# A change to a kernel

A Trainium2 kernel in raw Bass for eight cores. Each change is traced through the code before it is run; then its result is given, and at the end why.

## The reference

~~~python
import jax, jax.numpy as jnp
from jax import lax
import numpy as np
D_MODEL = 1024
BATCH = 8
SEQ = 2048
DEPTH = 1
DEC_BATCH = 128
DEC_SEQ = 1
PAST_LEN = 16384
PAGE_SIZE = 128
N_META = 16
POOL_WIDTH = D_MODEL // 2
POOL_WINDOWS = (2, 4, 8, 16)
POOL_GROUPS = len(POOL_WINDOWS)
POOL_GROUP = POOL_WIDTH // POOL_GROUPS
POOL_MAXW = max(POOL_WINDOWS)
POOL_BUF = POOL_MAXW - 1
HG_HEADS = 4
HG_WIDTH = D_MODEL // 2
HG_DK = 128
HG_DV = HG_WIDTH // HG_HEADS
HG_KTOT = HG_HEADS * HG_DK
HG_CHUNK = 64
D_FF = 4 * D_MODEL
EPS = 1e-6
SPLITS = (POOL_WIDTH, HG_KTOT, HG_KTOT, HG_WIDTH, HG_WIDTH, D_MODEL, D_MODEL)
N_IN = sum(SPLITS)
kernel_name = 'hybrid_pool_hgrn2_meta_decoder_step'
def _rmsnorm(x, g):
    xf = x.astype(jnp.float32)
    y = xf * lax.rsqrt(jnp.mean(xf * xf, axis=-1, keepdims=True) + EPS) * g.astype(jnp.float32)
    return y.astype(x.dtype)
def _pool_mix(u, pos):
    L = u.shape[1]
    cs = jnp.pad(jnp.cumsum(u, axis=1), ((0, 0), (POOL_MAXW, 0), (0, 0)))
    outs = []
    for gi, w in enumerate(POOL_WINDOWS):
        sl = slice(gi * POOL_GROUP, (gi + 1) * POOL_GROUP)
        wsum = cs[:, POOL_MAXW:, sl] - cs[:, POOL_MAXW - w:POOL_MAXW - w + L, sl]
        cnt = jnp.minimum(pos + 1, w).astype(jnp.float32)
        outs.append(wsum / cnt[None, :, None])
    return jnp.concatenate(outs, axis=-1) - u
def _hgrn_chunk(S0, q, k, v, g):
    C = q.shape[1]
    G = jnp.cumsum(g, axis=1)
    causal = jnp.tril(jnp.ones((C, C), dtype=bool))[None, :, :, None, None]
    diff = G[:, :, None] - G[:, None, :]
    decay = jnp.exp(jnp.where(causal, diff, -jnp.inf))
    A = jnp.einsum('bthk,btshk,bshk->bhts', q, decay, k)
    o = jnp.einsum('bhts,bshv->bthv', A, v) + jnp.einsum('bthk,bhkv->bthv', q * jnp.exp(G), S0)
    G_last = G[:, -1]
    S = jnp.exp(G_last)[..., None] * S0 + jnp.einsum('bshk,bshv->bhkv', k * jnp.exp(G_last[:, None] - G), v)
    return S, o
def _hgrn_scan(S0, q, k, v, g):
    B, L = q.shape[:2]
    n = L // HG_CHUNK
    def blk(a):
        return a.reshape(B, n, HG_CHUNK, *a.shape[2:]).swapaxes(0, 1)
    def step(S, inp):
        return _hgrn_chunk(S, *inp)
    S, o = lax.scan(step, S0, (blk(q), blk(k), blk(v), blk(g)))
    return S, o.swapaxes(0, 1).reshape(B, L, *o.shape[3:])
def _layer(x, pool_prev, S0, start_pos, prompt, lb, g_mix, w_in, w_pool, pool_scale,
           g_onorm, w_a, w_b, w_out, g_mlp, w_up, w_down):
    B, L, _ = x.shape
    f32 = jnp.float32
    h = _rmsnorm(x, g_mix)
    z = h @ w_in
    offs = [int(o) for o in np.cumsum(SPLITS)[:-1]]
    u, q, f, v, og, ga, gb = jnp.split(z, offs, axis=-1)
    u32 = u.astype(f32)
    if pool_prev is None:
        u_cat = u32
        pos = start_pos + jnp.arange(L)
    else:
        u_cat = jnp.concatenate([pool_prev.astype(f32), u32], axis=1)
        pos = start_pos - POOL_BUF + jnp.arange(POOL_BUF + L)
    pooled = _pool_mix(u_cat, pos)[:, -L:].reshape(B, L, POOL_GROUPS, POOL_GROUP)
    new_pool = u_cat[:, -POOL_BUF:].astype(x.dtype)
    ya = jnp.einsum('blgc,gcd->blgd', pooled, w_pool.astype(f32)).reshape(B, L, POOL_WIDTH)
    ya = (ya * pool_scale.astype(f32)).astype(x.dtype) @ w_a
    qh = jax.nn.silu(q.astype(f32)).reshape(B, L, HG_HEADS, HG_DK)
    fg = lb + (1.0 - lb) * jax.nn.sigmoid(f.astype(f32))
    kh = (1.0 - fg).reshape(B, L, HG_HEADS, HG_DK)
    gh = jnp.log(fg).reshape(B, L, HG_HEADS, HG_DK)
    vh = v.astype(f32).reshape(B, L, HG_HEADS, HG_DV)
    S0 = S0.astype(f32)
    if prompt:
        S, o_meta = _hgrn_chunk(S0, qh[:, :N_META], kh[:, :N_META], vh[:, :N_META], gh[:, :N_META])
        S, o_real = _hgrn_scan(S, qh[:, N_META:], kh[:, N_META:], vh[:, N_META:], gh[:, N_META:])
        o = jnp.concatenate([o_meta, o_real], axis=1)
    else:
        S, o = _hgrn_chunk(S0, qh, kh, vh, gh)
    o = _rmsnorm(o, g_onorm) * jax.nn.silu(og.astype(f32)).reshape(B, L, HG_HEADS, HG_DV)
    yb = o.reshape(B, L, HG_WIDTH).astype(x.dtype) @ w_b
    m = jax.nn.sigmoid(ga) * ya + jax.nn.sigmoid(gb) * yb
    x = x + m @ w_out
    h2 = _rmsnorm(x, g_mlp)
    x = x + jnp.square(jax.nn.relu(h2 @ w_up)) @ w_down
    return x, new_pool, S.astype(x.dtype)
def setup_inputs(seed: int = 0) -> dict:
    key = jax.random.key(seed)
    ks = jax.random.split(key, 20)
    nrm = jax.random.normal
    f32 = jnp.float32
    return {
        'x_prompt': nrm(ks[0], (BATCH, SEQ, D_MODEL), f32),
        'x_sample': nrm(ks[1], (DEC_BATCH, DEC_SEQ, D_MODEL), f32),
        'state_pool': nrm(ks[2], (DEPTH, DEC_BATCH, POOL_BUF, POOL_WIDTH), f32) * 0.5,
        'state_hgrn': nrm(ks[3], (DEPTH, DEC_BATCH, HG_HEADS, HG_DK, HG_DV), f32) * 0.5,
        'meta_tokens': nrm(ks[4], (N_META, D_MODEL), f32),
        'g_mix': 1.0 + 0.02 * nrm(ks[5], (DEPTH, D_MODEL), f32),
        'w_in': nrm(ks[6], (DEPTH, D_MODEL, N_IN), f32) * D_MODEL ** -0.5,
        'w_pool': nrm(ks[7], (DEPTH, POOL_GROUPS, POOL_GROUP, POOL_GROUP), f32) * POOL_GROUP ** -0.5,
        'pool_scale': 1.0 + 0.02 * nrm(ks[8], (DEPTH, POOL_WIDTH), f32),
        'hgrn_lb_logits': 0.5 * nrm(ks[9], (DEPTH + 1, HG_KTOT), f32),
        'g_onorm': 1.0 + 0.02 * nrm(ks[10], (DEPTH, HG_DV), f32),
        'w_a': nrm(ks[11], (DEPTH, POOL_WIDTH, D_MODEL), f32) * POOL_WIDTH ** -0.5,
        'w_b': nrm(ks[12], (DEPTH, HG_WIDTH, D_MODEL), f32) * HG_WIDTH ** -0.5,
        'w_out': nrm(ks[13], (DEPTH, D_MODEL, D_MODEL), f32) * D_MODEL ** -0.5,
        'g_mlp': 1.0 + 0.02 * nrm(ks[14], (DEPTH, D_MODEL), f32),
        'w_up': nrm(ks[15], (DEPTH, D_MODEL, D_FF), f32) * D_MODEL ** -0.5,
        'w_down': nrm(ks[16], (DEPTH, D_FF, D_MODEL), f32) * D_FF ** -0.5,
        'g_final': 1.0 + 0.02 * nrm(ks[17], (D_MODEL,), f32),
    }
def reference(x_prompt, x_sample, state_pool, state_hgrn, meta_tokens, g_mix, w_in, w_pool,
              pool_scale, hgrn_lb_logits, g_onorm, w_a, w_b, w_out, g_mlp, w_up, w_down, g_final):
    B = x_prompt.shape[0]
    lb_all = jnp.cumsum(jax.nn.softmax(hgrn_lb_logits.astype(jnp.float32), axis=0), axis=0)
    meta = jnp.broadcast_to(meta_tokens[None].astype(x_prompt.dtype), (B, N_META, D_MODEL))
    xp = jnp.concatenate([meta, x_prompt], axis=1)
    xs = x_sample
    pool_p, hgrn_p, pool_s, hgrn_s = [], [], [], []
    for l in range(DEPTH):
        params = (lb_all[l], g_mix[l], w_in[l], w_pool[l], pool_scale[l], g_onorm[l],
                  w_a[l], w_b[l], w_out[l], g_mlp[l], w_up[l], w_down[l])
        S_init = jnp.zeros((B, HG_HEADS, HG_DK, HG_DV), jnp.float32)
        xp, pp, sp = _layer(xp, None, S_init, 0, True, *params)
        xs, ps, ss = _layer(xs, state_pool[l], state_hgrn[l], PAST_LEN, False, *params)
        pool_p.append(pp)
        hgrn_p.append(sp)
        pool_s.append(ps)
        hgrn_s.append(ss)
    y_prompt = _rmsnorm(xp, g_final)[:, N_META:]
    y_sample = _rmsnorm(xs, g_final)
    new_pool_prompt = jnp.stack(pool_p)
    new_hgrn_prompt = jnp.stack(hgrn_p)
    new_pool_sample = jnp.stack(pool_s)
    new_hgrn_sample = jnp.stack(hgrn_s)
    return (y_prompt, y_sample, new_pool_prompt, new_hgrn_prompt, new_pool_sample, new_hgrn_sample)
~~~

## The kernel

This version passes the check below. Parts that the changes do not touch are left out, as marked.

~~~python
from contextlib import ExitStack
import numpy as np
import concourse.bass as bass
import concourse.mybir as mybir
from concourse.bass_utils import run_bass_kernel_spmd
F32 = mybir.dt.float32
BF16 = mybir.dt.bfloat16
U32 = mybir.dt.uint32
AF = mybir.ActivationFunctionType
ALU = mybir.AluOpType
AXX = mybir.AxisListType.X
EPS = 1e-6
# ... lines 13 to 20 left out
SEMAPHORES = (
    "f_mm", "v_mm", "u_mm", "q_mm", "og_mm", "ga_mm", "ya_mm", "gb_mm", "yb_mm", "o_mm", "x_tr",
    "kt_tr", "A_mm", "U_mm", "O_mm", "ob_tr", "pool_mm", "row_tr", "fold_mm", "so_mm", "sos_tr",
    "up_mm", "down_mm", "ups_mm", "ups_tr",
    "lbs", "exs", "x_sq", "xn", "sf_", "ln_", "ex_", "uext", "q32", "sog", "sga", "sgb", "ktT", "osq", "obT", "h2c",
    "row", "scast", "sosT", "rt", "foldA", "d_yA", "d_sq1", "d_sq2",
    "const", "xn0", "hT", "hB", "scan", "dlt", "kt", "qt", "v_", "sgate", "pstep", "pooled", "hist", "plc", "us_", "plS", "Ev", "AT", "Tst",
    "Smb", "red", "ob", "ya", "t2", "oadd", "x_sqd", "h2g", "fold1", "fold", "foldb", "skv", "fin", "yas", "ybs",
# ... lines 29 to 42 left out
class Banks:
    def __init__(self):
# ... lines 45 to 47 left out
        self.home = {}
# ... lines 49 to 51 left out
    def one(self, unit, sem, value):
# ... lines 53 to 55 left out
        self.home[unit] = b
        return b, [was] if was else []
    def two(self, unit, sem, value):
# ... lines 59 to 64 left out
        self.home[unit] = b
        return b, was
def build_program():
# ... lines 68 to 95 left out
    with ExitStack() as es:
        arena = es.enter_context(nc.sbuf_tensor("arena", [128, TOTAL // 2], BF16))
        ps = es.enter_context(nc.psum_tensor("ps", [128, 8, 512], F32))
        S = {n: es.enter_context(nc.semaphore(n)) for n in SEMAPHORES}
# ... lines 100 to 144 left out
        ident_b = keep(128, BF16)
# ... lines 146 to 173 left out
        qt = view(o_qt, 4 * 544, BF16).rearrange("p (h n) -> p h n", h=4)
        o_kt = take(4 * 1088)
        kt = view(o_kt, 4 * 544, BF16).rearrange("p (h n) -> p h n", h=4)
        scast = [view(o_kt + 1024 * i, 512, BF16) for i in range(2)]
# ... lines 178 to 233 left out
        psT = ps[:, 7, :].bitcast(BF16).rearrange("p (k n) -> p k n", k=8)
# ... lines 235 to 241 left out
        banks = Banks()
# ... lines 243 to 248 left out
        def ti(g, t):
            return 5 if t < 0 else 4 * g + t + (2 if g else 1)
# ... lines 251 to 287 left out
        def _(h):
            def xt(g, t):
                rows = 32 if t < 0 else 128
                b = banks.home["xt", g, t] = 4 + (xi(g, t) - 1) % 4
# ... lines 292 to 301 left out
                for k in range(8):
                    i = h.transpose(out=o[:, k, 0:rows], in_=src[0:rows, k * 128:(k + 1) * 128], identity=ident_b[0:rows, 0:rows])
                i.then_inc(S["x_tr"], 1)
            def xt_next(g, t):
# ... lines 306 to 310 left out
                for k in range(8):
                    i = h.transpose(out=o[:, k, :], in_=xn[t % 2][:, k * 128:(k + 1) * 128], identity=ident_b)
# ... lines 313 to 329 left out
            def f_unit(g, m):
                if m == 0:
                    h.wait_ge(S["hT"], xi(g, 3))
                feature(("f", g, m), wf[m // 2], m % 2, g, S["f_mm"], S["sf_"], ci(g, m))
# ... lines 334 to 380 left out
            def v_unit(g, t):
                if g == 0 and t == 0:
                    h.wait_ge(Sw["v"], 16)
                tokens(("v", g, t), wblk[SLOT["v"]], g, t, S["v_mm"], S["v_"], ti(g, t))
            def og_unit(g, t):
                if g == 0 and t == 0:
                    h.wait_ge(Sw["og"], 16)
                tokens(("og", g, t), wblk[SLOT["og"]], g, t, S["og_mm"], S["sog"], ti(g, t))
# ... lines 389 to 431 left out
                    for j in range(4):
                        k = 4 * i2 + j
                        i = h.matmul(ps[quart(j), 6 + half, :], lhsT=mT[:, k, 512:528], rhs=wo[:, k, half * 512:(half + 1) * 512], start=(i2 == 0), stop=(i2 == 1))
                i.then_inc(S["o_mm"], 1)
            def o_unit(g, t, half):
                rows = 128
                b, free = banks.one(("o", g, t, half), S["oadd"], gi(g, 2 * t + half))
                for f in free:
                    h.wait_ge(*f)
                if g == 0 and t == 0 and half == 0:
                    h.wait_ge(S["wo_in"], 16)
                for k in range(8):
                    if t == 0 and half == 0:
                        h.wait_ge(S["mrg"], gi(g, k))
                    i = h.matmul(ps[0:rows, b, :], lhsT=mT[:, k, 128 * t:128 * t + rows], rhs=wo[:, k, half * 512:(half + 1) * 512], start=(k == 0), stop=(k == 7))
                i.then_inc(S["o_mm"], 1)
            def o_first():
                to = []
                for half in range(2):
                    b, free = banks.one(("o", 3, 0, half), S["oadd"], gi(3, half))
                    to.append(b)
                    for f in free:
                        h.wait_ge(*f)
                for ks in (range(6), range(6, 8)):
                    for half in range(2):
                        for k in ks:
                            if half == 0:
                                h.wait_ge(S["mrg"], gi(3, k))
                            i = h.matmul(ps[:, to[half], :], lhsT=mT[:, k, 0:128], rhs=wo[:, k, half * 512:(half + 1) * 512], start=(k == 0), stop=(k == 7))
                        if ks[0]:
                            i.then_inc(S["o_mm"], 1)
# ... lines 463 to 469 stand in the diff
                h.wait_ge(S["v_"], 5)
                for k in range(4):
                    i = h.matmul(pU[:, k, :], lhsT=ktT[1][0:32, k, :], rhs=v_sp[0:32, k * 128:(k + 1) * 128], start=True, stop=True)
                i.then_inc(S["U_mm"], 1)
            def r_a(g, t):
                k = 4 * g + t
                c = 32 + 128 * t
                h.wait_ge(S["kt"], ci(g, 3))
                h.wait_ge(S["ktT"], kti(k) - 1)
                for n in range(4):
                    i = h.transpose(out=psT[:, n, :], in_=kt[:, n, c:c + 128], identity=ident_b)
                i.then_inc(S["kt_tr"], 1)
                h.wait_ge(S["qt"], ci(g, 3))
                if k < 2:
                    h.wait_ge(*banks.freed[4 + k])
                if k >= 2:
# ... lines 486 to 493 stand in the diff
                c = 32 + 128 * t
                h.wait_ge(S["ktT"], kti(k))
                h.wait_ge(S["v_"], ti(g, t))
                h.wait_ge(S["Tst"], k + 1)
                if k == 8:
                    h.wait_ge(S["sosT"], 1)
                if k == 12:
                    h.wait_ge(S["sosT"], 2)
                for n in range(4):
                    i = h.matmul(pU[:, n, :], lhsT=ktT[k % 2][:, n, :], rhs=v[:, t, n * 128:(n + 1) * 128], start=True, stop=True)
                i.then_inc(S["U_mm"], 1)
                h.wait_ge(S["AT"], k + 1)
                if k >= 2:
                    h.wait_ge(S["ob"], obi(k - 2))
                for n in range(4):
                    h.matmul(pO(k)[:, n, :], lhsT=AT[k % 2][:, n, :], rhs=v[:, t, n * 128:(n + 1) * 128], start=(n == 0), stop=False)
                h.wait_ge(S["Smb"], k + 1)
                for n in range(4):
                    i = h.matmul(pO(k)[:, n, :], lhsT=qt[:, n, c:c + 128], rhs=Smb[k % 2][:, n, :], start=False, stop=(n == 3))
                i.then_inc(S["O_mm"], 1)
            def r_p(k):
                rows = 128 if k < 16 else 16
                h.wait_ge(S["ob"], obi(k))
                b, free = banks.one(("obT", k), S["obT"], bti(k))
                for f in free:
                    h.wait_ge(*f)
                o = ps[:, b, :].bitcast(BF16).rearrange("p (k n) -> p k n", k=8)
                for n in range(4):
                    i = h.transpose(out=o[:, n, 0:rows], in_=ob[k % 2][0:rows, n * 128:(n + 1) * 128], identity=ident_b[0:rows, 0:rows])
                i.then_inc(S["ob_tr"], 1)
            def rows_out(src, n):
# ... lines 525 to 531 left out
                for k in range(4):
                    i = h.transpose(out=ps[0:16, b, k * 128:(k + 1) * 128], in_=src[:, k, :], identity=ident_f)
# ... lines 534 to 544 left out
            def sample_pool_turned():
# ... lines 546 to 549 left out
                for j in range(2):
                    i = h.transpose(out=ps[:, b, j * 128:j * 128 + 128], in_=plc[:, j * 128:j * 128 + 128], identity=ident_f)
# ... lines 552 to 561 left out
            def sample_o(b):
                h.wait_ge(S["scast"], b + 1)
                if b % 8 == 0:
                    h.wait_ge(S["ob"], obi(4 * (1 + b // 8) + 3))
                for n in range(4):
                    i = h.matmul(ps[:, 5, n * 16 + b:n * 16 + b + 1], lhsT=scast[b % 2][:, n * 128:(n + 1) * 128], rhs=sq[:, n, b:b + 1], start=True, stop=True)
                i.then_inc(S["so_mm"], 1)
            def sample_rows():
# ... lines 570 to 572 left out
                for n in range(4):
                    i = h.transpose(out=ps[0:16, b, n * 128:(n + 1) * 128], in_=osT[:, n, :], identity=ident_f)
# ... lines 575 to 686 left out
                yb_unit(g, 4)
                gb_unit(g, 6)
                yb_unit(g, 5)
                if st is not None:
                    sample_o(st + 4)
                gb_unit(g, 7)
                yb_unit(g, 6)
                if st is not None:
                    sample_o(st + 5)
                yb_unit(g, 7)
                if g == 3:
                    yb_samples()
            for t in (0, 1, -1):
                xt(0, t)
            f_first()
            for t in range(4):
                v_unit(0, t)
            v_unit(0, -1)
            for m in range(4):
                u_unit(0, m)
            q_unit(0, 0)
            q_unit(0, 1)
            q_unit(0, 2)
            meta_keys()
            q_unit(0, 3)
            banks.ring(4, 0)
            first_recurrence_and_a()
            banks.freed[4:] = [(S["ob"], obi(2)), (S["ob"], obi(3)), (S["Tst"], 5), (S["ktT"], kti(3))]
            banks.ring(8, banks.at % 4)
            b_and_samples(0)
            banks.ring(4, 0)
# ... lines 718 to 729 stand in the diff
                for t in range(4):
                    v_unit(g, t)
                for m in range(4):
                    u_unit(g, m)
                for m in range(4):
                    q_unit(g, m)
                recurrence_and_a(g)
                b_and_samples(g)
            o_first()
            for t in range(1, 4):
                o_unit(3, t, 0)
                o_unit(3, t, 1)
            o_samples(0)
            o_samples(1)
            def up_unit(g, f):
                W = wblk[f // 4]
                c = (f % 4) * 128
                b, free = banks.one(("up", g, f), S["rt"], un(g, f))
                for x in free:
                    h.wait_ge(*x)
                if g == 0 and f % 4 == 0:
                    h.wait_ge(Sw[HOME[f // 4]], 32)
                if f == 0:
                    h.wait_ge(S["h2g"], g + 1)
                for k in range(8):
                    i = h.matmul(ps[:, b, :], lhsT=W[:, k, c:c + 128], rhs=h2[hT_of(g)][:, 0:16, k, :], start=(k == 0), stop=(k == 7))
                i.then_inc(S["up_mm"], 1)
            def up_samples():
                h.wait_ge(S["d_x"], 11)
                for a in range(2):
                    for k in range(8):
# ... lines 761 to 763 left out
            def up_samples_turned():
# ... lines 765 to 769 left out
                for a in range(2):
                    for s in range(4):
                        i = h.transpose(out=o[:, a, s, :], in_=u2s[:, a, 128 * s:128 * s + 128], identity=ident_b)
# ... lines 773 to 822 left out
        def _(h):
            def x_sq(g, t):
                rows = 32 if t < 0 else 128
                z = 48 if t < 0 else 8 * t
                src = xsp if t < 0 else xr[t]
                if t < 0:
                    h.wait_ge(S["sp_in"], 32)
                else:
                    h.wait_ge(Sx[t], xuse("N", g))
                if sqi(g, t) > 1:
                    h.wait_ge(S["x_sq"], sqi(g, t) - 1)
                h.activation(out=sqj[0:rows, :], in_=src[0:rows, :], func=AF.Square, scale=1.0 / 32.0, accum_out=st[0:rows, z:z + 1]).then_inc(S["x_sq"], 1)
            def x_n(g, t):
                rows = 32 if t < 0 else 128
                z = 48 if t < 0 else 8 * t
                src = xsp if t < 0 else xr[t]
                h.wait_ge(S["x_rs"], rsi(g, t))
                dst = xnsp if t < 0 else xn[t % 2]
                if g == 0:
                    if t == 3:
                        h.wait_ge(S["x_tr"], xi(0, 1))
                elif t >= 2:
                    h.wait_ge(S["x_tr"], xi(g, t - 2))
                elif g == 1:
                    h.wait_ge(S["x_tr"], 5)
                else:
                    h.wait_ge(S["hB"], hbi(g - 2, t + 2))
                h.activation(out=dst[0:rows, :], in_=src[0:rows, :], func=AF.Copy, scale=st[0:rows, z + 2:z + 3]).then_inc(S["xn"], 1)
            def f_ev(g, m):
                h.wait_ge(S["f_mm"], ci(g, m))
                if g > 0:
                    h.wait_ge(S["qt"], ci(g - 1, m))
                if g == 1 and m == 0:
                    h.wait_ge(S["row_out"], 16)
                if g > 1:
                    h.wait_ge(Sss[m], 32 * (g - 1))
                if g == 0:
                    h.activation(out=T1[m][:, 0:272], in_=ps[:, m, 0:272], func=AF.Sigmoid, scale=-1.0)
                    h.activation(out=T1[m][:, 272:544], in_=ps[:, 4 + m, 0:272], func=AF.Sigmoid, scale=-1.0).then_inc(S["sf_"], 1)
                    return
                b = banks.home["f", g, m]
                h.activation(out=T1[m][:, 32:544], in_=ps[:, b, :], func=AF.Sigmoid, scale=-1.0).then_inc(S["sf_"], 1)
            def ln(g, m):
                c = 16 if g == 0 else 32
                h.wait_ge(S["sf_"], ci(g, m))
                if m >= 2:
                    h.wait_ge(S["kt"], ci(g, m - 2))
                elif g > 0:
                    h.wait_ge(S["t2"], gi(g - 1, 7))
                if g == 0 and m == 0:
                    h.wait_ge(S["const"], 3)
                h.activation(out=T2[m % 2][:, c:544], in_=T1[m][:, c:544], func=AF.Ln, scale=noml[:, m:m + 1], bias=1.0).then_inc(S["ln_"], 1)
            def exps(g, m):
                c = 16 if g == 0 else 32
                i = m % 2
                t2v = T2[i][:, 32:544].rearrange("p (t n) -> p t n", n=128)
                t3v = T3[m][:, 32:544].rearrange("p (t n) -> p t n", n=128)
                h.wait_ge(S["dlt"], ci(g, m))
                if g > 0 and m == 0:
                    h.wait_ge(S["Ev"], 2 * g)
                h.activation(out=D1[:, m, :], in_=t3v[:, :, 63:64].rearrange("p t o -> p (t o)"), func=AF.Exp)
                h.activation(out=D2[:, m, 1:5], in_=t2v[:, :, 127:128].rearrange("p t o -> p (t o)"), func=AF.Exp).then_inc(S["exs"], 1)
                h.wait_ge(S["exs"], 2 * ci(g, m) - 1)
# ... lines 886 to 891 stand in the diff
                if g == 0:
                    h.activation(out=u_s[:, m, :], in_=ps[:, b, 0:16], func=AF.Copy).then_inc(S["us_"], 1)
                h.activation(out=halves(g, uext[m][:, d0(g):544]), in_=wide(g, b), func=AF.Copy).then_inc(S["uext"], 1)
            def q_ev(g, m):
                h.wait_ge(S["q_mm"], ci(g, m))
                h.wait_ge(S["kt"], ci(g, m))
                b = banks.home["q", g, m]
                if g == 0:
                    h.activation(out=sq[:, m, :], in_=ps[:, b, 0:16], func=AF.Silu)
                h.activation(out=halves(g, q32[m][:, d0(g):544]), in_=wide(g, b), func=AF.Silu).then_inc(S["q32"], 1)
            def og_ev(g, t):
                h.wait_ge(S["og_mm"], ti(g, t))
                b = banks.home["og", g, t]
                if t < 0:
                    for j in range(4):
                        i = h.activation(out=sog_sp[0:32, 128 * j:128 * j + 128], in_=ps[lane(j), b, 0:128], func=AF.Silu)
                    i.then_inc(S["sog"], 1)
                else:
                    if g > 0:
                        h.wait_ge(S["ob"], obi(4 * (g - 1) + t))
                        h.wait_ge(Shb[2 + t // 2], 64 * g)
                    h.activation(out=sog[:, t, :], in_=ps[:, b, :], func=AF.Silu).then_inc(S["sog"], 1)
            def fold_scale():
                h.wait_ge(S["wp_in"], 16)
                h.wait_ge(S["pk_in"], 16)
                for gg in range(4):
                    h.activation(out=wpb[:, gg * 128:(gg + 1) * 128], in_=wpf[:, gg * 128:(gg + 1) * 128], func=AF.Copy, scale=psc[:, gg:gg + 1]).then_inc(S["fold1"], 1)
            def fold_ev(gg):
                h.wait_ge(S["fold_mm"], 2 * gg + 2)
                h.activation(out=wa[:, gg, 512:1024], in_=ps[:, banks.home["fold", gg, 1], :], func=AF.Copy).then_inc(S["foldA"], 1)
            def ga_ev(g, m):
                h.wait_ge(S["ga_mm"], gi(g, m))
                if m >= 2:
                    h.wait_ge(S["ya"], gi(g, m - 2))
                b = banks.home["ga", g, m]
# ... lines 927 to 929 left out
            def gb_ev(g, m):
# ... lines 931 to 933 left out
                else:
                    h.wait_ge(S["kt"], ci(g, 3))
                b = banks.home["gb", g, m]
# ... lines 937 to 939 left out
            def ktT_ev(k):
# ... lines 941 to 944 left out
                h.activation(out=ktT[k % 2][0:rows], in_=psT[0:rows, 0:4, :], func=AF.Copy).then_inc(S["ktT"], 1)
            def o_sq(k):
                h.wait_ge(S["O_mm"], k + 1)
# ... lines 948 to 950 left out
            def obT_ev(k):
# ... lines 952 to 955 left out
                o = ps[:, banks.home["obT", k], :].bitcast(BF16).rearrange("p (k n) -> p k n", k=8)
                h.activation(out=obT[:, :, c:c + rows], in_=o[:, 0:4, 0:rows], func=AF.Copy).then_inc(S["obT"], 1)
            def h2c(g, t):
# ... lines 959 to 968 left out
                h.activation(out=out, in_=src[0:rows, :].rearrange("p (k r j) -> p k r j", k=8, r=4), func=AF.Copy).then_inc(S["h2c"], 1)
            def row_ev(n):
                h.wait_ge(S["row_tr"], n + 1)
                if n == 0:
                    h.wait_ge(S["qt"], 4)
                else:
                    h.wait_ge(S["qt"], 16)
                h.activation(out=row[0:16, :], in_=ps[0:16, banks.home["row", n], :], func=AF.Copy).then_inc(S["row"], 1)
            def sample_cast(b):
                h.wait_ge(S["skv"], b + 1)
# ... lines 979 to 982 left out
                h.activation(out=scast[b % 2], in_=s0[b % 4].rearrange("p h n -> p (h n)"), func=AF.Copy).then_inc(S["scast"], 1)
            def sample_osT(i):
                h.wait_ge(S["so_mm"], 8 * (i + 1))
                src = ps[:, 5, 0:64].rearrange("p (h t) -> p h t", h=4)
                h.activation(out=osT[:, :, 8 * i:8 * i + 8], in_=src[:, :, 8 * i:8 * i + 8], func=AF.Copy).then_inc(S["sosT"], 1)
# ... lines 988 to 1124 left out
            u_ev(0, 1)
            u_ev(0, 2)
            exps(0, 2)
            u_ev(0, 3)
            exps(0, 3)
            q_ev(0, 0)
            q_ev(0, 1)
            q_ev(0, 2)
            ktT_ev(-1)
            q_ev(0, 3)
            fold_scale()
            first_recurrence_and_a()
            b_and_samples(0)
            for g in range(1, 4):
                f_ev(g, 0)
                if g > 1:
                    sample_cast(8 * (g - 2) + 6)
                f_ev(g, 1)
                if g > 1:
                    sample_cast(8 * (g - 2) + 7)
                f_ev(g, 2)
                f_ev(g, 3)
                if g > 1:
                    sample_osT(g - 2)
                ln(g, 0)
                ln(g, 1)
                exps(g, 0)
                h2c(g - 1, 0)
                exps(g, 1)
                ln(g, 2)
                h2c(g - 1, 1)
# ... lines 1156 to 1163 stand in the diff
                    q_ev(g, m)
                recurrence_and_a(g)
                b_and_samples(g)
            h2c(3, 0)
            h2c(3, 1)
            def relu(g, f):
                n = un(g, f)
                h.wait_ge(S["up_mm"], 32 * g + f + 1)
                if n == 1:
                    h.wait_ge(S["row_out"], 32)
                if n > 2:
                    h.wait_ge(S["aT"], n - 2)
                b = banks.home["up", g, f]
                h.activation(out=rt[f % 2][:, 0:512], in_=ps[:, b, :], func=AF.Relu).then_inc(S["rt"], 1)
            def relu_samples(a):
                n = 98 + a
                h.wait_ge(S["ups_mm"], 1)
                h.wait_ge(S["aT"], n - 2)
                h.activation(out=rt[(n - 1) % 2][:, 0:512], in_=ps[:, 4 + a, :], func=AF.Relu).then_inc(S["rt"], 1)
            squares = [(S["x_sq"], 16)]
            def square_of(rows, x, out, z, done):
                h.wait_ge(*squares[0])
                h.activation(out=out, in_=x, func=AF.Square, scale=1.0 / 32.0, accum_out=st[0:rows, z:z + 1]).then_inc(S[done], 1)
            def rows_of(g, t):
                return (128, xr[t], 8 * t) if t < 4 else (16, xsd, 48)
            def d_sq1(g, t):
                rows, x, z = rows_of(g, t)
                n = dn(g, t)
                h.wait_ge(Sxs if t == 4 else Sx[t], 48 if t == 4 else xuse("D", g))
                square_of(rows, x[0:rows, :], sqj[0:rows, :], z, "d_sq1")
                squares[0] = (S["d_sq1"], n + 1)
# ... lines 1195 to 1200 left out
            for g in range(4):
# ... lines 1202 to 1213 left out
                else:
# ... lines 1215 to 1225 left out
                    h.activation(out=rtl[:, 512:1024], in_=rtl[:, 512:1024], func=AF.Copy, scale=st[:, 29:30]).then_inc(S["d_yA"], 1)
# ... lines 1227 to 1229 left out
        def _(h):
# ... lines 1231 to 1237 left out
            def hT_ev(g, t):
                rows, c = (32, 0) if t < 0 else (128, base(g) + 128 * t)
                h.wait_ge(S["x_tr"], xi(g, t))
                o = ps[:, banks.home["xt", g, t], :].bitcast(BF16).rearrange("p (k n) -> p k n", k=8)
                h.tensor_tensor(out=hT[g % 2][:, :, c:c + rows], in0=o[:, :, 0:rows], in1=gmix.unsqueeze(2).to_broadcast([128, 8, rows]), op=ALU.mult).then_inc(S["hT"], 1)
            def h2_turn(g, t):
                rows = 128 if t < 4 else 32
                h.wait_ge(S["h2c"], ci(g, t))
                if g < 3 and t == 0:
                    h.wait_ge(S["O_mm"], 4 * g + 4)
                if g < 3 and t == 2:
                    h.wait_ge(S["ob"], obi(4 * g + 3))
                if g == 3 and t == 0:
                    h.wait_ge(S["gb_mm"], 32)
                if t == 4:
                    h.wait_ge(Shb[0], 256)
                out = hblk3[t] if g == 3 else hblk[t]
                h.transpose(out=out[0:rows, :], in_=xn[t % 2][0:rows, :]).then_inc(S["hB"], 1)
            def h2_scale(g, ks=range(8)):
                if ks[0] == 0:
                    h.wait_ge(Sh2l[g], 16)
                H = h2[hT_of(g)][:, 0:17 if g == 3 else 16]
                for k in ks:
                    i = h.tensor_scalar(out=H[:, :, k, :], in0=H[:, :, k, :], scalar1=gmlp[:, k:k + 1], scalar2=None, op0=ALU.mult)
                if ks[-1] == 7:
                    i.then_inc(S["h2g"], 1)
            def v_ev(g, t):
                h.wait_ge(S["v_mm"], ti(g, t))
                b = banks.home["v", g, t]
                if t < 0:
                    for j in range(4):
# ... lines 1269 to 1276 stand in the diff
                h.tensor_scalar(out=sk[:, m, :], in0=T1[m][:, 0:16], scalar1=oml[:, m:m + 1], scalar2=None, op0=ALU.mult).then_inc(S["sgate"], 1)
                h.wait_ge(S["sgate"], 2 * m + 1)
                h.tensor_scalar(out=sf[:, m, :], in0=sk[:, m, :], scalar1=-1.0, scalar2=1.0, op0=ALU.mult, op1=ALU.add).then_inc(S["sgate"], 1)
            def scan(g, m):
                c = 16 if g == 0 else 32
                h.wait_ge(S["ln_"], ci(g, m))
                if g > 0 and m < 2:
                    h.wait_ge(S["mrg"], gi(g - 1, 7))
                h.tensor_tensor_scan(out=T3[m][:, c:544], data0=smask[:, c - 16:528], data1=T2[m % 2][:, c:544], initial=0.0, op0=ALU.mult, op1=ALU.add).then_inc(S["scan"], 1)
            def delta(g, m):
                i = m % 2
                t2v = T2[i][:, 32:544].rearrange("p (t n) -> p t n", n=128)
                t3v = T3[m][:, 32:544].rearrange("p (t n) -> p t n", n=128)
                h.wait_ge(S["scan"], ci(g, m))
                if g == 0:
                    h.tensor_scalar(out=T2[i][:, 16:32], in0=T3[m][:, 16:32], scalar1=T3[m][:, 31:32], scalar2=None, op0=ALU.subtract)
                h.tensor_tensor(out=t2v, in0=t3v, in1=t3v[:, :, 63:64].to_broadcast([128, 4, 128]), op=ALU.subtract).then_inc(S["dlt"], 1)
            def k_(g, m):
                c = 16 if g == 0 else 32
                h.wait_ge(S["ex_"], ci(g, m))
                if g > 0 and m == 0:
                    h.wait_ge(S["A_mm"], 4 * g)
                if g > 1 and m == 0:
                    h.wait_ge(S["so_mm"], 8 * (g - 1))
                h.scalar_tensor_tensor(out=kt[:, m, c:544], in0=T1[m][:, c:544], scalar=oml[:, m:m + 1], in1=T2[m % 2][:, c:544], op0=ALU.mult, op1=ALU.mult).then_inc(S["kt"], 1)
            def q_(g, m):
                h.wait_ge(S["q32"], ci(g, m))
                h.wait_ge(S["ex_"], ci(g, m))
                if g > 0 and m == 0:
                    h.wait_ge(S["O_mm"], 4 * g)
                    for i in range(2):
                        h.wait_ge(Shb[i], 64 * g)
                h.tensor_tensor(out=qt[:, m, 32:544], in0=q32[m][:, 32:544], in1=T3[m][:, 32:544], op=ALU.mult).then_inc(S["qt"], 1)
# ... lines 1310 to 1326 left out
            def smb(k):
                h.wait_ge(S["Tst"], k + 1)
                h.wait_ge(S["Ev"], 2 * (k // 4) + 1)
                if k >= 2:
                    h.wait_ge(S["O_mm"], k - 1)
                h.tensor_tensor(out=Smb[k % 2], in0=T, in1=E[:, :, k % 4:k % 4 + 1].to_broadcast([128, 4, 128]), op=ALU.mult).then_inc(S["Smb"], 1)
            def A_ev(k):
                h.wait_ge(S["A_mm"], k + 1)
                if k >= 2:
                    h.wait_ge(S["O_mm"], k - 1)
                pA = pO(k)
                h.copy_predicated(out=AT[k % 2], mask=tri.bitcast(U32).unsqueeze(1).to_broadcast([128, 4, 128]), data=pA).then_inc(S["AT"], 1)
# ... lines 1339 to 1347 left out
            def norm2(k):
                rows, z = (128, 32 + 8 * (k % 2)) if k < 16 else (16, 48)
                g, t = k // 4, k % 4
                h.wait_ge(S["rstd"], k + 1)
                if k >= 2:
                    h.wait_ge(S["ob_tr"], bti(k - 2))
                if k < 16:
                    h.wait_ge(S["sog"], ti(g, t))
                    src, gate = ps[:, 4 + k % 2, :], sog[:, t, :]
                else:
                    src, gate = ps[0:16, 4, :], sog_sp[0:16, :]
                for n in range(4):
                    i = h.scalar_tensor_tensor(out=ob[k % 2][0:rows, n * 128:(n + 1) * 128], in0=src[:, n * 128:(n + 1) * 128], scalar=st[0:rows, z + 4 + n:z + 5 + n], in1=gate[:, n * 128:(n + 1) * 128], op0=ALU.mult, op1=ALU.mult)
                i.then_inc(S["ob"], 1)
            def ya_ev(g, m):
# ... lines 1363 to 1366 left out
                h.tensor_tensor(out=mT[:, m, 0:512], in0=ps[:, banks.home["ya", g, m], :], in1=sga[m % 2][:, base(g):base(g) + 512], op=ALU.mult).then_inc(S["ya"], 1)
            def yb_ev(g, m):
# ... lines 1369 to 1372 left out
                h.tensor_tensor(out=t2[m % 2][:, 0:512], in0=ps[:, banks.home["yb", g, m], :], in1=sgb[m % 2][:, base(g):base(g) + 512], op=ALU.mult).then_inc(S["t2"], 1)
# ... lines 1374 to 1394 left out
            def o_add(g, t, half):
                rows = 128
                dst = xr[t]
                h.wait_ge(S["o_mm"], gi(g, 2 * t + half))
                if half == 0:
                    h.wait_ge(Sx[t], xuse("R", g))
                b = banks.home["o", g, t, half]
                x = dst[0:rows, half * 512:(half + 1) * 512]
                h.tensor_tensor(out=x, in0=ps[0:rows, b, :], in1=x, op=ALU.add).then_inc(S["oadd"], 1)
            def sample_kv(b):
# ... lines 1405 to 1409 left out
                i.then_inc(S["skv"], 1)
            def pool_copy():
                h.wait_ge(S["pool_mm"], 1)
                h.tensor_copy(out=plc, in_=ps[:, banks.home["spool"], 0:256]).then_inc(S["plc"], 1)
            def sample_pool():
                h.wait_ge(S["pool_mm"], 2)
                h.wait_ge(S["us_"], 4)
                sums = ps[:, banks.home["spoolT"], 0:256].rearrange("p (j n) -> p j n", j=2)
# ... lines 1418 to 1420 left out
            def fold_ev(gg):
                h.wait_ge(S["fold_mm"], 2 * gg + 1)
                h.tensor_copy(out=wa[:, gg, 0:512], in_=ps[:, banks.home["fold", gg, 0], :]).then_inc(S["fold"], 1)
            def recurrence_and_a(g):
                k = 4 * g
                if g == 0:
                    fold_ev(0)
                A_ev(k)
                if g == 0:
                    fold_ev(1)
                    fold_ev(2)
                T_(k)
                smb(k + 1)
                if g == 0:
                    fold_ev(3)
                pool_end(g, 3)
                norm1(k)
                A_ev(k + 1)
                norm2(k)
                ya_ev(g, 0)
                T_(k + 1)
                smb(k + 2)
                norm1(k + 1)
                A_ev(k + 2)
                ya_ev(g, 1)
                norm2(k + 1)
                T_(k + 2)
                ya_ev(g, 2)
                smb(k + 3)
                if g == 0:
                    pool_copy()
# ... lines 1452 to 1460 stand in the diff
                    hT_ev(g + 1, 0)
                norm1(k + 3)
                ya_ev(g, 5)
                if g == 0:
                    hT_ev(1, 0)
                norm2(k + 3)
                ya_ev(g, 6)
                if g < 3:
                    hT_ev(g + 1, 1)
                if g == 3:
                    h.wait_ge(S["Tst"], 17)
                    h.wait_ge(S["Sm"], 16)
                    h.tensor_tensor(out=Sm, in0=T, in1=D2[:, :, 4:5].to_broadcast([128, 4, 128]), op=ALU.mult).then_inc(S["fin"], 1)
                    norm1(16)
                    norm2(16)
            def b_and_samples(g):
                st = 8 * (g - 1) if g in (1, 2) else None
                if g == 0:
                    h.wait_ge(S["wb_in"], 16)
                    h.tensor_scalar(out=wb, in0=wb, scalar1=gon[:, 0:1], scalar2=None, op0=ALU.mult).then_inc(S["foldb"], 1)
                ya_ev(g, 7)
                if g == 3:
                    ya_samples()
                if st is not None:
                    sample_kv(st)
                    sample_kv(st + 1)
                for m in range(8):
                    yb_ev(g, m)
                    if st is not None and m in (0, 1):
                        sample_kv(st + 2 + m)
                    if g < 3 and m in (0, 2):
# ... lines 1492 to 1504 left out
            h.memset(kt[:, :, 0:16], 0.0)
# ... lines 1506 to 1512 left out
            h.tensor_copy(out=ident_b, in_=ident_f)
# ... lines 1514 to 1530 left out
            v_ev(0, 0)
            scan(0, 0)
            v_ev(0, 1)
            delta(0, 0)
            scan(0, 1)
            v_ev(0, 2)
            delta(0, 1)
            k_(0, 0)
            v_ev(0, 3)
            v_ev(0, -1)
# ... lines 1541 to 1543 left out
            scan(0, 3)
            delta(0, 3)
            k_(0, 2)
            pool_end(0, 0)
            k_(0, 3)
            decay(0)
            q_(0, 0)
            q_(0, 1)
            pool_end(0, 1)
            q_(0, 2)
            q_(0, 3)
            meta_T()
            smb(0)
            pool_end(0, 2)
            recurrence_and_a(0)
            b_and_samples(0)
            for g in range(1, 4):
                o_add(g - 1, 0, 0)
                scan(g, 0)
                o_add(g - 1, 0, 1)
                delta(g, 0)
                scan(g, 1)
                o_add(g - 1, 1, 0)
                delta(g, 1)
                k_(g, 0)
                o_add(g - 1, 1, 1)
                k_(g, 1)
                o_add(g - 1, 2, 0)
                scan(g, 2)
                o_add(g - 1, 2, 1)
                delta(g, 2)
                h2_turn(g - 1, 0)
# ... lines 1576 to 1588 stand in the diff
                pool_end(g, 0)
                pool_end(g, 1)
                for m in range(4):
                    q_(g, m)
                pool_end(g, 2)
                recurrence_and_a(g)
                b_and_samples(g)
            for t in range(4):
                o_add(3, t, 0)
                o_add(3, t, 1)
            def square(g, f):
                n = un(g, f)
                h.wait_ge(S["rt"], n)
                h.tensor_tensor(out=aT[:, f, 0:512], in0=rt[f % 2][:, 0:512], in1=rt[f % 2][:, 0:512], op=ALU.mult).then_inc(S["aT"], 1)
            def square_samples(a):
                n = 98 + a
                h.wait_ge(S["rt"], n)
                r = rt[(n - 1) % 2][:, 0:512]
                h.tensor_tensor(out=u2s[:, a, :], in0=r, in1=r, op=ALU.mult).then_inc(S["aT"], 1)
            def samples_turned():
                h.wait_ge(S["ups_tr"], 1)
                o = ps[:, banks.home["upT"], :].bitcast(BF16).rearrange("p (a s j t) -> p a j s t", a=2, s=4, j=4)
                for a in range(2):
                    i = h.tensor_copy(out=aT[:, 16 * a:16 * a + 16, 512:528].rearrange("p (j s) t -> p j s t", s=4), in_=o[:, a, :, :, 0:16])
                i.then_inc(S["aTs"], 1)
            def rows_of(g, t):
                return (128, xr[t], 8 * t) if t < 4 else (16, xsd, 48)
            def d_1(g, t):
                rows, x, z = rows_of(g, t)
                n = dn(g, t)
                b = 4 + 2 * (n % 2)
                h.wait_ge(S["d_r1"], n + 1)
# ... lines 1621 to 1682 left out
        def _(h):
# ... lines 1684 to 1797 left out
            for g in range(1, 4):
                k = 4 * g
                sm(k)
                if g == 3:
                    h.wait_ge(S["f_mm"], 16)
                    load_wup(0)
                    h.wait_ge(S["v_mm"], 17)
# ... lines 1805 to 1887 left out
        def _(h):
# ... lines 1889 to 1924 left out
            def store_vs():
                h.wait_ge(S["v_"], 5)
                h.dma_start(out=vsd, in_=v_sp[0:16, :]).then_inc(S["vs_out"], 16)
            def load_vs(g):
                h.wait_ge(S["O_mm"], 4 * g + 4)
# ... lines 1930 to 1934 left out
            def load_s0(b):
                if b % 8 == 0:
                    h.wait_ge(S["qt"], ci(1 + b // 8, 3))
                    if b == 0:
                        h.wait_ge(S["row_out"], 16)
                if b >= 4:
                    h.wait_ge(Sss[b % 4], 16 * (b // 4))
                    h.wait_ge(S["scast"], b - 3)
                h.dma_start(out=s0[b % 4], in_=sth[b].rearrange("a k v -> k a v")).then_inc(Ssl[b % 4], 16)
            def store_s0(b):
                h.wait_ge(S["skv"], b + 1)
# ... lines 1946 to 1990 left out
            for g in range(1, 4):
# ... lines 1992 to 2024 left out
                else:
# ... lines 2026 to 2033 left out
                    h.wait_ge(S["O_mm"], 16)
# ... lines 2035 to 2119 left out
~~~

## The check

Each version is built for the chip and then run in the instruction-level simulator with its race detector on. The run must end, and the outputs must be finite and agree with the reference within bounds. A version can fail by a data race, a semaphore race, a deadlock, NaN or inf, wrong values, a read of memory that it has not written, or a refusal by the build. The simulator fills memory that was never written with NaN and refuses most reads of bytes that still belong to an earlier tile.

## Change 1, to the kernel above

~~~diff
--- before.py
+++ after.py
@@ -463,7 +463,7 @@
             def meta_keys():
                 h.wait_ge(S["kt"], 4)
                 for k in range(4):
-                    i = h.transpose(out=psT[0:32, k, :], in_=kt[:, k, 0:32], identity=ident_b)
+                    i = h.transpose(out=psT[:, k, :], in_=kt[:, k, 0:128], identity=ident_b)
                 i.then_inc(S["kt_tr"], 1)
             def meta_state():
                 h.wait_ge(S["ktT"], 1)
@@ -486,8 +486,7 @@
                     h.wait_ge(S["ob"], obi(k - 2))
                 pA = pO(k)
                 for n in range(4):
-                    h.matmul(pA[0:64, n, :], lhsT=kt[:, n, c:c + 64], rhs=qt[:, n, c:c + 128], start=True, stop=True)
-                    i = h.matmul(pA[64:128, n, 64:128], lhsT=kt[:, n, c + 64:c + 128], rhs=qt[:, n, c + 64:c + 128], start=True, stop=True)
+                    i = h.matmul(pA[:, n, :], lhsT=kt[:, n, c:c + 128], rhs=qt[:, n, c:c + 128], start=True, stop=True)
                 i.then_inc(S["A_mm"], 1)
             def r_o(g, t):
                 k = 4 * g + t
@@ -718,12 +717,12 @@
             for g in range(1, 4):
                 f_unit(g, 0)
                 f_unit(g, 1)
+                f_unit(g, 2)
                 if g > 1:
                     sample_o(8 * (g - 2) + 6)
-                f_unit(g, 2)
+                f_unit(g, 3)
                 if g > 1:
                     sample_o(8 * (g - 2) + 7)
-                f_unit(g, 3)
                 for t in range(4):
                     o_unit(g - 1, t, 0)
                     o_unit(g - 1, t, 1)
@@ -886,6 +885,12 @@
                 h.activation(out=T3[m][:, 32:544], in_=T2[i][:, 32:544], func=AF.Exp).then_inc(S["exs"], 1)
                 h.wait_ge(S["exs"], 2 * ci(g, m))
                 h.activation(out=T2[i][:, c:544], in_=T2[i][:, c:544], func=AF.Exp, scale=-1.0).then_inc(S["ex_"], 1)
+            def v_ev(g, t):
+                h.wait_ge(S["v_mm"], ti(g, t))
+                h.wait_ge(S["O_mm"], 4 * (g - 1) + t + 1)
+                if g > 1 and t == 0:
+                    h.wait_ge(S["skv"], 8 * (g - 1))
+                h.activation(out=v[:, t, :], in_=ps[:, banks.home["v", g, t], :], func=AF.Copy).then_inc(S["v_"], 1)
             def u_ev(g, m):
                 h.wait_ge(S["u_mm"], ci(g, m))
                 b = banks.home["u", g, m]
@@ -1156,8 +1161,12 @@
                 ln(g, 3)
                 exps(g, 2)
                 h2c(g - 1, 2)
+                v_ev(g, 0)
                 exps(g, 3)
+                v_ev(g, 1)
+                v_ev(g, 2)
                 h2c(g - 1, 3)
+                v_ev(g, 3)
                 for m in range(4):
                     u_ev(g, m)
                 for m in range(4):
@@ -1269,8 +1278,6 @@
                         i = h.tensor_copy(out=v_sp[0:32, 128 * j:128 * j + 128], in_=ps[lane(j), b, 0:128])
                     i.then_inc(S["v_"], 1)
                 else:
-                    if g > 0:
-                        h.wait_ge(S["O_mm"], 4 * (g - 1) + t + 1)
                     h.tensor_copy(out=v[:, t, :], in_=ps[:, b, :]).then_inc(S["v_"], 1)
             def sample_f(m):
                 h.wait_ge(S["sf_"], m + 1)
@@ -1452,9 +1459,9 @@
                 A_ev(k + 3)
                 norm1(k + 2)
                 ya_ev(g, 3)
-                norm2(k + 2)
                 if g == 0:
                     sample_pool()
+                norm2(k + 2)
                 T_(k + 3)
                 ya_ev(g, 4)
                 if g in (1, 2):
@@ -1576,13 +1583,11 @@
                 scan(g, 3)
                 o_add(g - 1, 3, 0)
                 delta(g, 3)
+                o_add(g - 1, 3, 1)
                 h2_turn(g - 1, 1)
                 k_(g, 2)
-                o_add(g - 1, 3, 1)
                 k_(g, 3)
                 decay(g)
-                for t in range(4):
-                    v_ev(g, t)
                 smb(4 * g)
                 h2_turn(g - 1, 2)
                 h2_turn(g - 1, 3)
~~~

### Trace

1. The hunks in order:
 - `meta_keys`: the transposes widen from `psT[0:32, k, :]` / `kt[:, k, 0:32]` to 128 rows (bank 7, `kt_tr`).
 - `r_a`: two partial matmuls per head become one 128x128 matmul into `pA` (banks 4 and 5, `A_mm`).
 - PE loop: `f_unit(g, 2)` and `f_unit(g, 3)` each move one place ahead of a `sample_o`.
 - ACT gains a `v_ev` with waits on `v_mm`, `O_mm` and `skv`, writing `v`, incrementing `v_`.
 - ACT loop: four `v_ev` calls around `exps(g, 3)` and `h2c(g - 1, 3)`.
 - DVE `v_ev` loses its `g > 0` wait.
 - DVE: `sample_pool()` goes ahead of `norm2(k + 2)` for g = 0.
 - DVE loop: `o_add(g - 1, 3, 1)` goes ahead of `h2_turn(g - 1, 1)`, and the `v_ev` calls leave.

2. `meta_keys`. Are all columns of `kt[:, k, 0:128]` written? `h.memset(kt[:, :, 0:16], 0.0)` covers 0:16, and `k_(0, m)` with c = 16 covers 16:544. `h.wait_ge(S["kt"], 4)` follows all four. The output is 128 bf16 columns per k, four of the eight slots of `psT`, so it stays in bank 7. Rows 0:32 receive the same values. Rows 32:128 are extra, and the next `r_a` overwrites them with its own transposes after `ktT`. The f readers of bank 7 take all partitions and precede `kt` = 4 through `ln`, `exps` and `k_`. The row count in `ktT_ev(-1)` is left out.

3. `r_a` shape and banks. `lhsT=kt[:, n, c:c + 128]` gives M = 128; rhs has N = 128; four heads fill 512 fp32, one bank. For k = 0 and 1 the wait is `banks.freed[4 + k]`; for k = 2, 7 and 15 it is `ob` at `obi(k - 2)`. These guard the entire bank, as `norm2` reads all 128 rows. The extra block `pA[64:128, n, 0:64]` lies in that same bank.

4. Accumulation bits. Each `start=True` clears the bank's bits but no data, as the Trainium skill's PSUM page states. None of the A matmuls accumulates, so the heads survive each other. Later the O group has `start=(n == 0)`: head 0 clears the bank, heads 1 to 3 overwrite, then the second loop adds. Nothing from A leaks into O.

5. Values in the added block: s >= 64, t < 64. Here `qt` holds exp(G_t - G_63) and `kt` holds exp(G_63 - G_s), so the product is exp(G_t - G_s), above one. Can it overflow? `lb` is a sigmoid of a difference with deviation about 0.7, so the smallest of 512 channels is near 0.11. There the mean log gate is about -0.67, and 127 steps give about 85, with a spread near 5. exp(88.7) is the fp32 limit, so inf in some entries of this block is plausible. The single operands, near exp(43), remain finite.

6. Does such an entry reach anything? The only reader before O overwrites it is `A_ev`: `copy_predicated(out=AT..., mask=tri..., data=pA)`. The block has t < s and so is outside a causal mask. `AT` is kept there rather than multiplied, and the old code already left this block holding stale data. An inf would therefore stop in PSUM. What remains is whether the run objects to an inf in an intermediate; the printed lines do not settle it.

7. PE order. For g = 2: f0, f1, f2, `sample_o(6)`, f3, `sample_o(7)`. ACT: `f_ev(0)`, cast 6, `f_ev(1)`, cast 7, `f_ev(2)`, `f_ev(3)`, `sample_osT(0)`. No cast waits for f3, and `f_ev(3)` is after cast 7. Then `so_mm` = 8 releases `sample_osT(0)`. `sample_o` keeps bank 5, while the ring at this point is `banks.ring(4, 0)`. No cycle appears.

8. ACT `v_ev`: operands. PSUM fp32 to SBUF through Copy on ACT is legal. `banks.home["v", g, t]` is filled by `tokens` in the earlier PE block. The bank is freed by `v_` at `ti(g, t)`, which still increments once per tile: g = 1 gives 6, 7, 8, 9.

9. Can ACT's increments mix with DVE's first five in `v_`? `v_ev(1, 0)` waits `O_mm` >= 1. PE reaches that only after `meta_state`, which waits `v_` >= 5. All DVE increments come first, so waits at 1 to 5 can be met only by DVE.

10. Overwriting `v`. Its last PE readers in group g - 1 are `r_o`'s U and O matmuls; `O_mm` >= 4(g - 1) + t + 1 follows both. `load_vs` waits `O_mm` at 4g + 4, which suggests that sample values may be placed in that area; its target is left out. If `sample_kv` reads them, the write of `v` has to follow those reads. The new `skv` >= 8(g - 1) orders this on ACT: 8 at g = 2, 16 at g = 3. All sample updates of a group precede the next DVE group loop, whose printed lines call none, so the wait can be met. It stands before t = 0 and holds the later ACT copies too.

11. Deadlock through `v_ev`. By ring count, eight o units precede the v units over four banks: v0 needs the `oadd` of o(2,0), v1 that of o(2,1), v2 that of o(3,0), v3 that of o(3,1). ACT reaches `v_ev(g, 0)` after `exps(g, 2)`. DVE has o(2,0) after `k_(g, 1)`, requiring only `exps(g, 1)`. Thus v0 completes.

12. Next, `exps(g, 3)` needs `delta(g, 3)`, which comes after `h2_turn(g - 1, 0)` and `scan(g, 3)`; these need `h2c(g - 1, 0)` and `ln(g, 3)`, both earlier on ACT. `v_ev(g, 2)` needs o(3,0), ahead of delta 3. `h2c(g - 1, 3)` can need `h2_turn(g - 1, 1)`, which DVE issues after o(3,1), waiting only on an earlier h2c. `v_ev(g, 3)` then finds o(3,1) done. `k_(g, 2)` and `k_(g, 3)` need earlier exps. The chain runs.

13. The moved `o_add(g - 1, 3, 1)` keeps its place in the `oadd` count, still eighth. Its wait on `o_mm` involves PE only, whose eighth o unit needs an early `oadd`. No new wait arises.

14. DVE `v_ev` without its wait serves only g = 0, where `v` is first written. The `v_mm` wait remains.

15. `sample_pool` before `norm2(2)`: it waits `pool_mm` >= 2 and `us_` >= 4. `us_` is complete from the four g = 0 u evacuations. `pool_mm` 2 comes from `sample_pool_turned`, whose input `plc` is issued earlier by `pool_copy`. A cycle would need PE to wait on `ob` of tile 2 before that transpose; the order in `first_recurrence_and_a` is left out. This stays a moderate risk, and nothing printed shows a cycle.

16. Weighing: the riskiest new access is ACT's write of `v`, closed by `h.wait_ge(S["O_mm"], 4 * (g - 1) + t + 1)` and the `skv` wait. The remaining risks are an overflow in the masked A block, which the predicated copy drops, then the unseen PE place of the pool transpose. Neither is shown to fail, so a pass is the likelier forecast.

Verdict before the run: it passes the check (chance of passing: 60 in 100).

### Result

The version produced NaN or inf.

~~~text
NonfiniteError: ps has 5 nonfinite elements, 0.00762939453125%
~~~

## Trying a fix

Steps 5 and 6 name it: the overflow in `pA[64:128, n, 0:64]`. The message's 0.00762939453125% makes 5 entries one part of 65536, or 128 by 512: the `pA` that `A_ev` reads, mask or no mask. Restoring the two partial matmuls never computes the block.

~~~diff
--- before.py
+++ after.py
@@ -487,5 +487,6 @@
                 pA = pO(k)
                 for n in range(4):
-                    i = h.matmul(pA[:, n, :], lhsT=kt[:, n, c:c + 128], rhs=qt[:, n, c:c + 128], start=True, stop=True)
+                    h.matmul(pA[0:64, n, :], lhsT=kt[:, n, c:c + 64], rhs=qt[:, n, c:c + 128], start=True, stop=True)
+                    i = h.matmul(pA[64:128, n, 64:128], lhsT=kt[:, n, c + 64:c + 128], rhs=qt[:, n, c + 64:c + 128], start=True, stop=True)
                 i.then_inc(S["A_mm"], 1)
             def r_o(g, t):
~~~

The two matmuls are those of the passing kernel; the block they skip keeps finite data from the bank's earlier use, and `tri` drops it. `A_mm` still rises once per tile, and the banks and waits stay the same. What remains is a second fault that the inf hid: the `v_ev` calls on ACT, the early `sample_pool()` or the widened `meta_keys`. Steps 7 to 15 found no cycle or missing order there, so a pass is likely. Chance of passing: 85 in 100.

The patched version failed with a data race.

~~~text
RaceCondition: Single-core race (core 0)
WRITE(arena) without proper synchronization with prior op READ(arena) which is Activation instruction #214, but this WRITE is only synchronized with Activation instructions through #212.
Prior Instruction I-6366 : ACT Activation out=[dt.bfloat16@arena_set+83680:[[112560, 128], [1, 512]]] in=[dt.float32@arena_set+53520:[[56280, 128], [1, 512]], 0, 1, 0] func=ActivationFunctionType.Copy  update:S[scast]++1
Current Instruction I-6377 : ACT Activation out=[dt.float32@arena_set+53552:[[56280, 128], [1, 512]]] in=[dt.float32@ps_set+1024:[[4096, 128], [1, 512]], 0, -1, 0] func=ActivationFunctionType.Sigmoid  update:S[sf_]++1
~~~

### A second try, on top of the first

The run reports no inf; a race that the first fault hid now shows. I-6366 is a `sample_cast` reading an fp32 buffer at 53520, and I-6377 an `f_ev` writing from 53552, column 32 of a `T1[m]` on the same bytes. Likely `T1[m]` shares its bytes with `s0[m]`, as the `Sss[m]` wait suggests, so cast 8(g - 2) + 6 meets `f_ev(g, 2)` and the next cast `f_ev(g, 3)`. The `Sss[m]` wait covers the store, which follows `skv` and not the cast. Before, `f_unit(g, 2)` and `f_unit(g, 3)` each followed the `sample_o` that had waited for that `scast`, so `f_mm` carried the order; the moved `f_unit` lines broke this for both. A repair must order each cast before its write. A `scast` wait in `f_ev` does so and keeps the new PE order.

~~~diff
--- before.py
+++ after.py
@@ -857,4 +857,6 @@
                 if g > 1:
                     h.wait_ge(Sss[m], 32 * (g - 1))
+                if g > 1 and m >= 2:
+                    h.wait_ge(S["scast"], 8 * (g - 2) + m + 5)
                 if g == 0:
                     h.activation(out=T1[m][:, 0:272], in_=ps[:, m, 0:272], func=AF.Sigmoid, scale=-1.0)
~~~

The counts are 7 and 8 at g = 2, 15 and 16 at g = 3, one past the cast's index. ACT issues both casts before `f_ev(g, 2)`, so the waits are met by earlier instructions and add no cycle. For m = 0 and 1, `f_mm` still follows the `sample_o` calls of casts 4 and 5. The remaining risk is another order that `f_mm` or DVE's old `v_ev` carried for a left-out line; a pass is likelier. Chance of passing: 77 in 100.

The patched version passed the check.

The run confirms that both failures are gone from the simulator, with the patched version not run on a chip. The `scast` wait restores the cast-before-write order and leaves the new PE order. The price is the change's single 128x128 matmul, taken back whole. The first try's list of what could still fail left out the moved `f_unit` lines, and the race came from them. The message showed one overlap; the pair for the other m was argued, and neither wait was tested alone. That the skipped block keeps finite data rests on left-out lines.

## Why change 1 failed

The rule that decides the first fault is the check's: NaN or inf fails, not only in the outputs but also in an operand that is read, as `A_ev` reads `pA`. The passing kernel never formed the block, since its second matmul wrote only `pA[64:128, n, 64:128]`.

The second rule is the race detector's: ACT's program order alone does not order a write after an earlier read on the same engine; a wait or an explicit drain has to carry it. Before the change `sample_o`'s `scast` wait stood ahead of `f_unit` on PE, so `f_mm` carried it.

On a chip the block is likely harmless, though not run: the mask keeps it out of `AT`, and the O group's `start=(n == 0)` clears the bank's bits so that its matmuls overwrite, by the Trainium skill's PSUM page.

The trace in hindsight. Step 5 found the first fault, "inf in some entries of this block is plausible", but step 6 set it aside: "What remains is whether the run objects to an inf in an intermediate; the printed lines do not settle it." The check lists "NaN or inf" among the failures without limiting it to the outputs, and `A_ev` reads the entire `pA`, so masking the result does not keep the operand finite. Step 16 then counted the predicated copy as a defence and forecast a pass.

Step 7 tested only for a cycle. It noted that "`f_ev(3)` is after cast 7", which is program order on ACT, and did not ask which semaphore carried that order once `f_unit(g, 2)` and `f_unit(g, 3)` had moved. `f_ev`'s `Sss[m]` wait was the printed hint that `T1[m]` shares bytes with `s0[m]`.

To carry over. When a causal score block split to skip a masked quadrant is merged into one matmul, bound the exponent of the newly computed masked entries: a predicated copy keeps them out of the result, but not out of a finiteness check on its input. When a producer moves ahead of another unit's wait, look for the buffer reuse whose order that wait carried, even between two instructions of one engine.
